# A change to a kernel

A Trainium2 kernel in Tile. Each change is traced through the code before it is run; then its result is given, and at the end why.

## The inputs

From the reference program:

~~~python
D_MODEL = 1024
BATCH = 1
SEQ = 128
DEPTH = 1
DEC_BATCH = 1
DEC_SEQ = 256
PAST_LEN = 128
GRID_W = 64
N_DIR = 2
N_BRANCH = 3
N_ADA = 9
D_FF = 2816
CONV_K = 3
EPS = 1e-6
S5_WIDTH = 512
S5_GROUP = 16
S5_GROUPS = S5_WIDTH // S5_GROUP
S5_STATE = 64
SSD_WIDTH = 512
SSD_HEADDIM = 64
SSD_HEADS = SSD_WIDTH // SSD_HEADDIM
SSD_GROUPS = 2
SSD_STATE = 64
SSD_CHUNK = 128
SSD_CONV_DIM = SSD_WIDTH + 2 * SSD_GROUPS * SSD_STATE
DN_HEADS = 4
DN_DK = 128
DN_DV = 128
DN_QK = DN_HEADS * DN_DK
DN_V = DN_HEADS * DN_DV
DN_CHUNK = 64
DN_CONV_DIM = 2 * DN_QK + DN_V
IN_SEGMENTS = (S5_WIDTH, SSD_WIDTH, SSD_CONV_DIM, N_DIR * SSD_HEADS, DN_CONV_DIM, N_DIR * DN_HEADS, N_DIR * DN_HEADS, DN_V, N_BRANCH * D_MODEL)
IN_WIDTH = sum(IN_SEGMENTS)
IN_SPLITS = tuple(int(s) for s in np.cumsum(IN_SEGMENTS)[:-1])
kernel_name = 'hybrid_s5_ssd_deltanet_diffusion_step'
~~~

The reference program's inputs, by name, type and shape:

~~~text
x_prompt: float32 [1, 128, 1024]
x_sample: float32 [1, 256, 1024]
state_s5_re: float32 [1, 1, 2, 32, 64]
state_s5_im: float32 [1, 1, 2, 32, 64]
state_ssd: float32 [1, 1, 2, 8, 64, 64]
state_dn: float32 [1, 1, 2, 4, 128, 128]
c: float32 [1, 1024]
c_ctx: float32 [1024]
ada_w: float32 [1, 1024, 9216]
ada_b: float32 [1, 9216]
norm_g: float32 [1, 3, 1024]
ffn_wi: float32 [1, 2, 1024, 5632]
ffn_wo: float32 [1, 2, 2816, 1024]
w_in: float32 [1, 1024, 6944]
s5_lam_re: float32 [1, 2, 32, 64]
s5_lam_im: float32 [1, 2, 32, 64]
s5_log_dt: float32 [1, 2, 32]
s5_b_re: float32 [1, 2, 32, 64, 16]
s5_b_im: float32 [1, 2, 32, 64, 16]
s5_c_re: float32 [1, 2, 32, 16, 64]
s5_c_im: float32 [1, 2, 32, 16, 64]
s5_d: float32 [1, 512]
s5_glu: float32 [1, 2, 512, 1024]
ssd_conv_w: float32 [1, 3, 768]
ssd_conv_b: float32 [1, 768]
ssd_dt_bias: float32 [1, 2, 8]
ssd_a_log: float32 [1, 2, 8]
ssd_d: float32 [1, 8]
ssd_norm_g: float32 [1, 512]
ssd_w_out: float32 [1, 512, 1024]
dn_conv_w: float32 [1, 3, 1536]
dn_dt_bias: float32 [1, 2, 4]
dn_a_log: float32 [1, 2, 4]
dn_norm_g: float32 [1, 128]
dn_w_out: float32 [1, 512, 1024]
w_out: float32 [1, 1024, 1024]
final_norm_g: float32 [1024]
~~~

## The kernel

This version passes the check below. Parts that the changes do not touch are left out, as marked.

~~~python
from contextlib import ExitStack
import numpy as np
import concourse.bass as bass
import concourse.tile as tile
from concourse import mybir
from concourse._compat import with_exitstack
from concourse.masks import make_identity
F32 = mybir.dt.float32
FR = mybir.dt.float32r
I32 = mybir.dt.int32
BF16 = mybir.dt.bfloat16
AF = mybir.ActivationFunctionType
ALU = mybir.AluOpType
AX = mybir.AxisListType
PSUM = bass.MemoryType.PSUM
DRAM = bass.MemoryType.DRAM
P = 128
D = 1024
KD = 8
T = 384
TC = 128
DFF = 2816
NF = 22
NH = 11
EPS = 1e-6
# ... lines 26 to 29 left out
RAWB = 3
HLB = 2
NW4 = 3
NSG = 2
NPM = 2
GK = ()
NSC = 0
NEARLY = (0, 0, 2, 1, 2)
NYF = 3
ROOT = True
# ... lines 40 to 42 left out
NPS = 2
NPC = 1
CHPS = "BCBA"
NAR = 6
VSEC = (2, 3, 4, 8)
TSEC = (5, 6, 7)
TW = T + 2
HALVES = ((0, 0, TC), (1, TC, T))
SMALL_SHAPES = {
# ... lines 52 to 55 left out
SMALL = list(SMALL_SHAPES)
NFIRST = 3
def pack(inp):
# ... lines 59 to 66 left out
    rows = aw[:, :, list(VSEC)]
# ... lines 68 to 87 left out
    def two(s, d):
        r = np.concatenate([s[0, 0], d[0, 0], s[0, 1], d[0, 1]])
        return c(np.broadcast_to(r, (P, 24)))
# ... lines 91 to 107 left out
    o["dmask"] = c(np.tile(np.eye(32, 16, dtype=np.float32), (4, 1)))
# ... lines 109 to 120 left out
    o["id64"] = c(np.tile(np.eye(64, dtype=np.float32), (2, 1)))
    o["eye16"] = c(np.broadcast_to(np.eye(16, dtype=np.float32).reshape(256), (P, 256)))
    small = [o.pop(n).reshape(P, -1) for n in SMALL]
# ... lines 124 to 127 left out
def tile_hybrid(ctx: ExitStack, tc: tile.TileContext, a, o):
    nc = tc.nc
    V, S, G, PE = nc.vector, nc.scalar, nc.gpsimd, nc.tensor
    const = ctx.enter_context(tc.tile_pool(name="const", bufs=1))
    wst = ctx.enter_context(tc.tile_pool(name="wst", bufs=1))
    tmp = ctx.enter_context(tc.tile_pool(name="tmp", bufs=2))
    small = ctx.enter_context(tc.tile_pool(name="small", bufs=2))
    b6 = ctx.enter_context(tc.tile_pool(name="b6", bufs=NB6))
    psd = ctx.enter_context(tc.tile_pool(name="psd", bufs=3, space=PSUM))
    psm = ctx.enter_context(tc.tile_pool(name="psm", bufs=3, space=PSUM))
    def psD(shape):
        return psd.tile(shape, F32, name="ps_d", tag="ps_d")
    def psA(shape):
        return psm.tile(shape, F32, name="ps_m", tag="ps_m", bufs=NPM)
    def psB(shape):
        return psm.tile(shape, F32, name="ps_s", tag="ps_s", bufs=NPS)
    def psC(shape):
        return psm.tile(shape, F32, name="ps_c", tag="ps_c", bufs=NPC)
    ident = const.tile([P, P], F32, name="ident")
    make_identity(nc, ident)
    ones = const.tile([P, P], F32, name="ones")
    G.memset(ones, 1.0)
    acc = small.tile([P, T], F32, name="acc", tag="acc", bufs=1)
    xv = [t[:, q] for t in (b6.tile([P, 4, T], F32, name="x1", tag="b6") for _ in range(2)) for q in range(4)]
    for m in range(KD):
        nc.sync.dma_start(out=xv[m], in_=a["x"][:, m, :])
    sv, smalls = {}, []
    for q, names in enumerate((SMALL[:NFIRST], SMALL[NFIRST:])):
        t = const.tile([P, sum(int(np.prod(SMALL_SHAPES[n])) for n in names)], F32, name=f"smalls{q}")
        smalls.append(t)
        at = 0
# ... lines 159 to 170 left out
    c32 = const.tile([P, KD, 32], F32, name="c32")
    G.memset(c32, 0.0)
    S.activation(c32[:, :, 0:2], cond, AF.Silu)
    mod = const.tile([P, 72, 2], F32, name="mod")
    def big(nm, shape=(3, 512)):
        t = b6.tile([P, 4 * TW], F32, name=nm, tag="b6")[:, 0:1536]
        if len(shape) == 2:
            return t.rearrange("p (a b) -> p a b", b=shape[1])
        return t.rearrange("p (a b c) -> p a b c", b=shape[1], c=shape[2])
    def blocks(nm, n, dt=F32):
        out = []
        while len(out) < n:
            t = b6.tile([P, 4, T], dt, name=nm, tag="b6")
            out += [t[:, q] for q in range(min(4, n - len(out)))]
        return out
    def ada_first(ap, n):
        pt = psm.tile([P, 512], F32, name="ps_m", tag="ps_m", bufs=NPM)
        for q in range(4):
            raw = ap.tile([P, 2, 512], F32, name="araw1", tag="araw", bufs=NAR)
# ... lines 190 to 195 left out
        rows = ap.tile([P, 512], F32, name="arows", tag="arows", bufs=1)
        S.copy(rows, pt)
        pt2 = psm.tile([P, 4, 4, 32], F32, name="ps_m", tag="ps_m", bufs=NPM)
        for b in range(4):
            PE.transpose(pt2[:, b].rearrange("p g r -> p (g r)"), rows[:, b * P:b * P + P], ident)
        t = small.tile([P, 2, 2, 2], F32, name="at", tag="at")
# ... lines 202 to 206 left out
    def ada_cols(s, rowp):
        for n in range(4):
            pt = psD([P, 256])
            for h in range(2):
                raw = wst.tile([P, 4, 256], F32, name="wraw", tag="wraw", bufs=RAWB)
# ... lines 212 to 221 left out
            t = small.tile([P, 2, 2], F32, name="at3", tag="at3")
# ... lines 223 to 226 left out
    def ada_rest(ap, secs, after=None, bufs=NAR):
        cb = ap.tile([P, 2, D], F32, name="cb")
# ... lines 229 to 232 left out
        for s in secs:
            t = small.tile([P, KD, 2], F32, name="at2", tag="at2")
            for b in range(KD):
                raw = ap.tile([P, D], F32, name="araw", tag="araw", bufs=bufs)
                nc.sync.dma_start(out=raw, in_=a["ada2"][VSEC.index(s), b])
                for e in range(2):
                    junk = ap.tile([P, D], BF16, name="ajunk", tag="ajunk", bufs=1)
# ... lines 240 to 243 left out
    def msec(s):
        return mod[:, 8 * s:8 * s + 8, :]
    def split_w(dram, nk, w=P, into=None):
        raw = wst.tile([P, nk, w], F32, name="wraw", tag="wraw", bufs=RAWB)
        nc.sync.dma_start(out=raw, in_=dram)
        hi, lo = into or (wst.tile([P, nk, w], FR, name=n, tag=n, bufs=HLB) for n in ("whi", "wlo"))
        S.copy(hi, raw)
        V.tensor_tensor(lo, raw, hi.bitcast(F32), op=ALU.subtract)
        return hi, lo
    def mm3(pt, w, xh, xl, k0, nk, start, stop):
        hi, lo = w
        for k in range(nk):
            PE.matmul(pt, hi[:, k, :], xh[k0 + k], start=start and k == 0, stop=False)
            PE.matmul(pt, hi[:, k, :], xl[k0 + k], start=False, stop=False)
            PE.matmul(pt, lo[:, k, :], xh[k0 + k], start=False, stop=stop and k == nk - 1)
    def rsqrt(y, x, root=False):
        t = small.tile(list(x.shape), F32, name="rsq", tag=f"rsq{x.shape[-1]}_{len(x.shape)}")
# ... lines 261 to 266 left out
        h = small.tile(list(x.shape), F32, name="rsh", tag=f"rsh{x.shape[-1]}_{len(x.shape)}")
        V.tensor_scalar(h, x, -0.5, None, op0=ALU.mult)
        for _ in range(1 if root else 3):
# ... lines 270 to 272 left out
    def sq_add(acc, xv, m):
        if m == 0:
            S.activation(acc, xv[0], AF.Square)
            return
        s = tmp.tile([P, T], F32, name="sq", tag="t384", bufs=NT3)
        S.activation(s, xv[m], AF.Square)
        V.tensor_tensor(acc, acc, s, op=ALU.add)
    def rstd_bcast(acc, width, copy=True, ps=None, rest=(), root=False):
# ... lines 281 to 285 left out
        r = small.tile([P, 3], F32, name="rs", tag="rs")
        V.tensor_scalar(r, st, 1.0 / width, EPS, op0=ALU.mult, op1=ALU.add)
        y = small.tile([P, 3], F32, name="ry", tag="ry")
# ... lines 289 to 294 left out
        rb = small.tile([P, T], F32, name="rb", tag="rb", bufs=1)
        S.copy(rb, pb)
        return rb
    def mod_scale(n, ks=slice(0, KD), r=None):
        r = small.tile([P, KD, 2], F32, name="mscale", tag="mscale") if r is None else r
        V.scalar_tensor_tensor(r[:, ks], msec(3 * n + 1)[:, ks], 1.0,
                               ng[:, n, ks].unsqueeze(2).to_broadcast([P, ks.stop - ks.start, 2]),
                               op0=ALU.add, op1=ALU.mult)
        return r
    def scaled(n):
        sc, sh = mod_scale(n), msec(3 * n)
        parts = [[b6.tile([P, 4, TW], FR, name=nm, tag="b6") for _ in range(2)] for nm in ("xh", "xl")]
# ... lines 307 to 309 left out
        xh, xl = ([t[k // 4][:, k % 4] for k in range(KD)] for t in parts)
        def step(xv, k):
            for e, s0, s1 in HALVES:
                S.activation(xh[k][:, s0:s1], xv[k][:, s0:s1], AF.Identity, scale=sc[:, k, e:e + 1])
                V.scalar_tensor_tensor(xl[k][:, s0:s1], xv[k][:, s0:s1], sc[:, k, e:e + 1],
                                       xh[k][:, s0:s1].bitcast(F32), op0=ALU.mult, op1=ALU.subtract)
        return xh, xl, sc, step
    def modnorm(rb, sc, xv, n, sections=None):
        hh, hl = blocks("hh", KD, FR), blocks("hl", KD, FR)
        sh = msec(3 * n)
        for k in range(KD):
# ... lines 321 to 323 left out
            t = tmp.tile([P, T], F32, name="nt", tag="t384", bufs=NT3)
# ... lines 325 to 332 left out
    def shifts(pt):
        t = small.tile([P, 2], F32, name="shc", tag="shc", bufs=4)
        V.tensor_copy(t, pt[:, T:TW])
        return t
    def ffn(f, xv, hh, hl, fill, rb=None, done=None, early=(), fill2=None):
        early = list(early)
        tw = T if rb is None else TW
        for part in range(2):
            gh, gl = blocks("gh", NH, FR), blocks("gl", NH, FR)
            for j in range(NH):
# ... lines 343 to 347 left out
                sa = tmp.tile([P, T], F32, name="sa", tag="t384", bufs=NT3)
                g = tmp.tile([P, T], F32, name="g", tag="t384", bufs=NT3)
# ... lines 350 to 366 left out
            if part == 0:
                gate = small.tile([P, KD, 2], F32, name="gate", tag="gate")
                V.tensor_scalar(gate, msec(2 if f == 0 else 8), 0.5, None, op0=ALU.mult)
            for m in range(KD):
                py = psd.tile([P, T], F32, name="ps_d", tag="ps_d")
# ... lines 372 to 380 left out
                if part == 1:
                    if m == 0:
                        acc = small.tile([P, T], F32, name="acc", tag="acc", bufs=1)
# ... lines 384 to 388 left out
    dram = ctx.enter_context(tc.tile_pool(name="dram", bufs=1, space=DRAM))
    dX = dram.tile([KD, P, T], F32, name="dX")
    dS = dram.tile([8, P, 2, 4, P], F32, name="dS")
    dE = dram.tile([8, P, 2, 2, 2, P], F32, name="dE")
    dK = dram.tile([4, 2, 4, 32, 240], F32, name="dK")
    dU = dram.tile([512, 8, 48], F32, name="dU")
    dL = dram.tile([2, 3, 4, P, 64], F32, name="dL")
    dI = dram.tile([2, 2, 3, 4, P, 64], F32, name="dI")
    dM = dram.tile([KD, 3, P, T], F32, name="dM")
    dZ = dram.tile([3, P, 512], F32, name="dZ")
    mu = const.tile([P, 2, 2, 32], F32, name="mu")
    def cmul(eng, out_r, out_i, xr, xi, yr, yi, t1, t2, neg_i=False):
        eng.tensor_tensor(out_r, xr, yr, op=ALU.mult)
        eng.tensor_tensor(t1, xi, yi, op=ALU.mult)
        eng.tensor_tensor(out_r, out_r, t1, op=ALU.subtract)
        eng.tensor_tensor(out_i, xr, yi, op=ALU.mult)
        eng.tensor_tensor(t2, xi, yr, op=ALU.mult)
        if neg_i:
            eng.scalar_tensor_tensor(out_i, out_i, -1.0, t2, op0=ALU.mult, op1=ALU.subtract)
        else:
            eng.tensor_tensor(out_i, out_i, t2, op=ALU.add)
    def s5_params(sp, after):
        lre, lim = sv["s5lam_re"], sv["s5lam_im"]
        n = [0]
        def t32():
            n[0] += 1
            return sp.tile([P, 32], F32, name=f"s5t{n[0]}")
        dt, mag, th, nn, rr, ab, sn, cs = (t32() for _ in range(8))
        S.activation(dt, sv["s5dt"], AF.Exp)
        V.tensor_tensor(mag, lre, dt, op=ALU.mult)
        S.activation(mag, mag, AF.Exp)
        V.tensor_tensor(th, lim, dt, op=ALU.mult)
        big = 12582912.0
# ... lines 422 to 435 left out
        pw = sp.tile([P, 2, 10, 32], F32, name="pw")
# ... lines 437 to 440 left out
        ta = sp.tile([P, 4, 32], F32, name="pwa")
        tb = sp.tile([P, 4, 32], F32, name="pwb")
# ... lines 443 to 447 left out
        V.tensor_scalar(mu[:, 1, 0], pw[:, 1, 8], -1.0, None, op0=ALU.mult)
        V.tensor_copy(mu[:, 1, 1], pw[:, 0, 8])
        den, t1, t2, cr, ci, lm = (t32() for _ in range(6))
        V.tensor_tensor(den, lre, lre, op=ALU.mult)
        V.tensor_tensor(t1, lim, lim, op=ALU.mult)
        V.tensor_tensor(den, den, t1, op=ALU.add)
# ... lines 454 to 456 left out
        V.tensor_tensor(cr, lm, lre, op=ALU.mult)
        V.tensor_tensor(t1, li, lim, op=ALU.mult)
        V.tensor_tensor(cr, cr, t1, op=ALU.add)
        V.tensor_tensor(cr, cr, den, op=ALU.mult)
        V.tensor_tensor(ci, li, lre, op=ALU.mult)
        V.tensor_tensor(t2, lm, lim, op=ALU.mult)
        V.tensor_tensor(ci, ci, t2, op=ALU.subtract)
        V.tensor_tensor(ci, ci, den, op=ALU.mult)
        bb = sp.tile([P, 2, 32, 32], F32, name="bb")
        G.memset(bb, 0.0)
        braw = sp.tile([P, 2, 32, 16], F32, name="braw")
        V.tensor_copy(braw[:, 0, 0, 0:1], after[:, 0:1])
        nc.sync.dma_start(out=braw, in_=a["s5b"])
        craw = sp.tile([P, 2, 32, 16], F32, name="craw")
        V.tensor_copy(craw[:, 0, 0, 0:1], after[:, 0:1])
        nc.sync.dma_start(out=craw, in_=a["s5c"])
        b12 = sp.tile([P, 1280], F32, name="tt", tag="tt")
# ... lines 474 to 476 left out
        pq = sp.tile([P, 2, 10, 32], F32, name="pq")
        pb = sp.tile([P, 2, 8, 32], F32, name="pb")
# ... lines 479 to 483 left out
    def s5_tables(sp, b, bb, craw, pq, pb):
        g0 = 4 * b
        gs = slice(g0, g0 + 4)
        E = sp.tile([P, 2, 4, 10, 16], F32, name="tE", bufs=1)
        B = sp.tile([P, 2, 4, 8, 16], F32, name="tB", bufs=1)
        def pv(t, ri, n):
            return t[:, ri, :, gs].rearrange("p k g -> p g k").unsqueeze(3).to_broadcast([P, 4, n, 16])
        def cv(t, ri, n):
            return t[:, ri, gs, 0:16].unsqueeze(2).to_broadcast([P, 4, n, 16])
        def outer(dst, co, pq, n):
            t = sp.tile([P, 1280], F32, name="tt", tag="tt")[:, 0:128 * n].rearrange("p (r g k i) -> p r g k i", r=2, g=4, i=16)
            for ri in range(2):
                V.tensor_tensor(dst[:, ri], cv(co, 0, n), pv(pq, ri, n), op=ALU.mult)
                V.tensor_tensor(t[:, ri], cv(co, 1, n), pv(pq, ri, n), op=ALU.mult)
            V.tensor_tensor(dst[:, 0], dst[:, 0], t[:, 1], op=ALU.subtract)
            return t
        t = outer(E, craw, pq, 10)
        V.scalar_tensor_tensor(E[:, 1], E[:, 1], -1.0, t[:, 0], op0=ALU.mult, op1=ALU.subtract)
        for j in range(2):
            for ri in range(2):
                nc.sync.dma_start(out=dE[2 * (b % 4) + j, :, b // 4, ri],
                                  in_=E[:, ri, 2 * j:2 * j + 2, 1:9, :].rearrange("p g k o -> p g (k o)"))
        yield
        t = outer(B, bb, pb, 8)
        V.tensor_tensor(B[:, 1], B[:, 1], t[:, 0], op=ALU.add)
        st = sp.tile([P, 2, 4, P], F32, name="tS", bufs=1)
        for ri in range(2):
            pt = psm.tile([P, 4, P], F32, name="ps_m", tag="ps_m", bufs=NPM)
            for g in range(4):
                PE.transpose(pt[:, g], B[:, ri, g].rearrange("p s i -> p (s i)"), ident)
            S.copy(st[:, ri], pt)
        nc.sync.dma_start(out=dS[b], in_=st)
        pf = psm.tile([P, P], F32, name="ps_m", tag="ps_m", bufs=NPM)
        pr = psm.tile([P, P], F32, name="ps_m", tag="ps_m", bufs=NPM)
        for ri in range(2):
            for g in range(4):
                for pt, r0, k0 in ((pf, 0, 0), (pr, 64, 2)):
                    PE.matmul(pt[32 * g:32 * g + 32, :], bb[r0:r0 + 64, ri, g0 + g, :],
                              E[r0:r0 + 64, ri, g, k0:k0 + 8, :].rearrange("p k o -> p (k o)"),
                              start=ri == 0, stop=ri == 1, tile_position=(r0, 32 * g))
        kc = sp.tile([P, 240], F32, name="tK", bufs=2)
        S.copy(kc[:, 0:128], pr)
        V.tensor_tensor(kc[:, 112:128], kc[:, 112:128], pf[:, 0:16], op=ALU.add)
        V.scalar_tensor_tensor(kc[:, 112:128], sv["dmask"], sv["s5d"][:, b:b + 1], kc[:, 112:128],
                               op0=ALU.mult, op1=ALU.add)
        S.copy(kc[:, 128:240], pf[:, 16:128])
        nc.sync.dma_start(out=dK[b % 4, b // 4].rearrange("g i c -> (g i) c"), in_=kc)
        yield
    tri, lev, id64 = sv["tri"], sv["lev"], sv["id64"]
    LE, GE, GT, LT = (tri[:, n, :] for n in range(4))
    INCL, STRICT = (LE, GE), (GT, LT)
    def dense_in(blk, hh, hl, tw=T, ps=psD):
        pt = ps([P, tw])
        mm3(pt, split_w(a["win"][blk], KD), hh, hl, 0, KD, True, True)
        return pt
    def unscaled(dst, pt, rb):
        n = dst.shape[0]
        V.tensor_tensor(dst, pt[0:n, 0:T], rb[0:n], op=ALU.mult)
        b = shifts(pt)
        for e, s0, s1 in HALVES:
            S.activation(dst[:, s0:s1], dst[:, s0:s1], AF.Identity, bias=b[0:n, e:e + 1])
    def scalars(mp, xh, xl, rb):
        pt = psB([P, TW])
        mm3(pt, split_w(a["wsm"], KD), xh, xl, 0, KD, True, True)
        row = mp.tile([32, T], F32, name="smrow")
        unscaled(row, pt, rb)
        p2 = psm.tile([P, 3, 32], F32, name="ps_m", tag="ps_m", bufs=NPM)
        for x in range(3):
            PE.transpose(p2[:, x, :], row[:, x * P:x * P + P], ident[0:32, 0:32])
        z, e, r, z2, p, da = (mp.tile([P, 3, 24], F32, name=f"sm{n}") for n in "zerypd")
        V.tensor_tensor(z, p2[:, :, 0:24], sv["dtb"].unsqueeze(1).to_broadcast([P, 3, 24]), op=ALU.add)
        V.scalar_tensor_tensor(e, z, -1.0, z, op0=ALU.mult, op1=ALU.min)
        S.activation(e, e, AF.Exp)
        beta = mp.tile([P, 3, 8], F32, name="beta")
        S.activation(beta, p2[:, :, 24:32], AF.Exp, scale=-1.0)
        nal = mp.tile([P, 24], F32, name="nal")
        S.activation(nal, sv["alog"], AF.Exp)
        V.tensor_scalar(beta, beta, 1.0, None, op0=ALU.add)
        V.reciprocal(beta, beta)
        V.tensor_scalar(r, e, 2.0, None, op0=ALU.add)
        V.reciprocal(r, r)
        V.tensor_tensor(e, e, r, op=ALU.mult)
        V.tensor_tensor(z2, e, e, op=ALU.mult)
# ... lines 567 to 569 left out
        V.scalar_tensor_tensor(p, p, 1.0, e, op0=ALU.add, op1=ALU.mult)
        V.tensor_scalar(z, z, 0.0, None, op0=ALU.max)
        sp = mp.tile([P, 3, 24], F32, name="spl")
        V.scalar_tensor_tensor(sp, p, 2.0, z, op0=ALU.mult, op1=ALU.add)
        V.scalar_tensor_tensor(da, sp, -1.0, nal.unsqueeze(1).to_broadcast([P, 3, 24]), op0=ALU.mult, op1=ALU.mult)
        pe = psm.tile([P, 3, 2, 3, 12], F32, name="ps_m", tag="ps_m", bufs=NPM)
        for d in range(2):
            dd = da[:, :, 12 * d:12 * d + 12]
            for kind, m in enumerate((INCL[d], STRICT[d], ones)):
                PE.matmul(pe[:, kind, d], m, dd, start=True, stop=True)
        E = mp.tile([P, 3, 2, 3, 12], F32, name="Eexp")
        S.activation(E.rearrange("p a b c d -> p (a b c d)"), pe.rearrange("p a b c d -> p (a b c d)"), AF.Exp)
        return sp, da, beta, E
    def conv(wk, t2, pt, blk, bias, dst=None, rb=None):
        w = sv["cw"][:, blk, :]
        ur = t2("ur", None)[:, 0:T]
        if rb is None:
            S.copy(ur, pt)
        else:
            unscaled(ur, pt, rb)
        cv = wk.tile([P, T], F32, name="cv", tag="sgate", bufs=NSG)
        V.tensor_scalar(cv, ur, w[:, 1:2], None, op0=ALU.mult)
        lat_i = ur[:, TC:T].rearrange("p (r c) -> p r c", c=64)
        lat_o = cv[:, TC:T].rearrange("p (r c) -> p r c", c=64)
        for tap, (o0, o1, i0, i1) in ((0, (1, None, 0, -1)), (2, (0, -1, 1, None))):
            ws = w[:, tap:tap + 1]
            oc, ic = cv[:, 0:TC][:, o0:o1], ur[:, 0:TC][:, i0:i1]
            V.scalar_tensor_tensor(oc, ic, ws, oc, op0=ALU.mult, op1=ALU.add)
            ol, il = lat_o[:, :, o0:o1], lat_i[:, :, i0:i1]
            V.scalar_tensor_tensor(ol, il, ws, ol, op0=ALU.mult, op1=ALU.add)
        dst = cv if dst is None else dst
        S.activation(dst, cv, AF.Silu, bias=bias if bias is not None else 0.0)
        return dst
    def transposes(srcs, ps=None):
        pt = ps([P, len(srcs), P]) if ps else psm.tile([P, len(srcs), P], F32, name="ps_m", tag="ps_m", bufs=NPM)
        for n, s in enumerate(srcs):
            PE.transpose(pt[:, n, :], s, ident)
        return pt
    def bc(v, shape, axis):
        return v.unsqueeze(axis).to_broadcast(shape)
    def mixer(es, xv, acc, xh, xl, sc):
        mp = es.enter_context(tc.tile_pool(name="mp", bufs=1))
        wk = es.enter_context(tc.tile_pool(name="wk", bufs=1))
        def t2(nm, shape=(4, P), dt=F32):
            t = wk.tile([P, 512], dt, name=nm, tag="t2", bufs=NT2)
            return t if shape is None else t.rearrange("p (a b) -> p a b", b=shape[1])
        def t1(nm):
            return wk.tile([P, 4, 64], F32, name=nm, tag="t1", bufs=NT1)
        def t3(nm, dt=F32):
            return tmp.tile([P, T], dt, name=nm, tag="t384", bufs=NT3)
        def w4(nm):
            return wk.tile([P, 2, 4, P], F32, name=nm, tag="w4", bufs=NW4)
        def weave(*gens):
            live = list(gens)
            while live:
                for g in list(live):
                    if next(g, live) is live:
                        live.remove(g)
        def chain(*gens):
            for g in gens:
                yield from g
        def beside(*gens):
            live = list(gens)
            while live:
                for g in list(live):
                    if next(g, live) is live:
                        live.remove(g)
                    else:
                        yield
        X3 = [slice(x * P, x * P + P) for x in range(3)]
        H2 = [slice(0, 64), slice(64, P)]
        pts = [dense_in(m, xh, xl, TW) for m in range(2)]
        rb = rstd_bcast(acc, D)
        for m in range(4):
            pt = pts[m] if m < 2 else dense_in(m, xh, xl, TW, psD if m < 3 else psC)
            ur = t2("ur", None)[:, 0:T]
            V.tensor_tensor(ur, pt[:, 0:T], rb, op=ALU.mult)
            bu = shifts(pt)
            us = wk.tile([P, 8, 48], F32, name="us", tag="sgate", bufs=NSG)
            for e, s0, s1 in HALVES:
                S.activation(us[:, :, s0 // 8:s1 // 8], ur[:, s0:s1].rearrange("p (c s) -> p s c", s=8),
                             AF.Identity, bias=bu[:, e:e + 1])
            nc.sync.dma_start(out=dU[m * P:m * P + P], in_=us)
        hh, hl = modnorm(rb, sc, xv, 1)
        sp, da, beta, E = scalars(mp, xh, xl, rb)
        E1, E2, E3 = (E[:, n] for n in range(3))
        strict = mp.tile([P, 2, P], FR, name="strict")
        S.copy(strict, tri[:, 2:4])
        dahl = mp.tile([P, 2, 3, 24], F32, name="dahl")
        V.tensor_copy(dahl[:, 0].bitcast(FR), da)
        V.tensor_tensor(dahl[:, 1], da, dahl[:, 0], op=ALU.subtract)
        UU = big("UU", (32, 48))
        du = dU.rearrange("(g i) s c -> s i g c", i=16)
        for s in range(8):
            nc.sync.dma_start(out=UU[16 * s:16 * s + 16], in_=du[s])
        Ss = [big("Ss", (2, 16, 48)) for q in range(2)]
        def chunk_inputs(b):
            sw = w4("sw")
            nc.sync.dma_start(out=sw, in_=dS[b])
            pt = psB([P, 2, 4, 48])
            for ri in range(2):
                for g in range(4):
                    PE.matmul(pt[:, ri, g], sw[:, ri, g], UU[:, 4 * b + g], start=True, stop=True)
            dst = Ss[b // 4][:, :, 4 * (b % 4):4 * (b % 4) + 4]
            S.copy(dst[0:64], pt[0:64])
            S.copy(dst[64:128, :, :, 0:16], pt[64:128, :, :, 15::-1])
            S.copy(dst[64:128, :, :, 16:48], pt[64:128, :, :, 47:15:-1])
        ktok, vtok = big("ktok", (3, 4, P)), big("vtok", (3, 4, P))
        qtok = big("qtok", (3, 4, P))
        ss = mp.tile([P, 2, 3, 4], F32, name="ssqk")
        for which, tokt in ((1, ktok), (0, qtok), (2, vtok)):
            for m in range(4):
                if which == 1 and m < NSC:
                    raw = conv(wk, t2, dense_in(10 + 4 * which + m, xh, xl, TW, psB), 6 + 4 * which + m, None, rb=rb)
                else:
                    raw = conv(wk, t2, dense_in(10 + 4 * which + m, hh, hl), 6 + 4 * which + m, None)
                pt = transposes([raw[:, X3[x]] for x in range(3)])
                S.copy(tokt[:, :, m], pt)
                if which < 2:
                    sq = raw
                    S.activation(sq, pt.rearrange("p a b -> p (a b)"), AF.Square)
                    V.tensor_reduce(ss[:, which, :, m], sq.rearrange("p (a b) -> p a b", b=P), axis=AX.X, op=ALU.add)
                if which == 0:
                    chunk_inputs(2 * m)
                    chunk_inputs(2 * m + 1)
        V.tensor_scalar(ss, ss, EPS, None, op0=ALU.add)
        rq = mp.tile([P, 2, 3, 4], F32, name="rqk")
        rsqrt(rq.rearrange("p a b c -> p (a b c)"), ss.rearrange("p a b c -> p (a b c)"))
        V.tensor_scalar(rq[:, 0], rq[:, 0], float(128.0 ** -0.5), None, op0=ALU.mult)
        qT, kT = big("qT", (4, T)), big("kT", (4, T))
        for which, tokt, dst in ((1, ktok, kT), (0, qtok, qT)):
            for x in range(3):
                eng = V if which else G
                eng.tensor_tensor(tokt[:, x], tokt[:, x], bc(rq[:, which, x], [P, 4, P], 2), op=ALU.mult)
                pt = transposes([tokt[:, x, m] for m in range(4)])
                S.copy(dst[:, :, X3[x]], pt)
        for j in range(31):
            x0 = j if j in range(1, 16) else 16 + j
            nx = 2 if 0 < j < 16 else 1
            cur = slice(x0, x0 + 17, 16) if nx == 2 else slice(x0, x0 + 1)
            prv = slice(x0 - 1, x0 + 16, 16) if nx == 2 else slice(x0 - 1, x0)
            for q, eng in enumerate((V, G)):
                gs = slice(16 * q, 16 * q + 16)
                t = [wk.tile([P, 2, 2, 16], F32, name=f"sc{q}{w}", tag=f"sc{q}{w}", bufs=2) for w in range(2)]
                for w in range(2):
                    hv = sv["s5h"][:, w:w + 1, gs] if j == 0 else Ss[q][:, w, :, prv].rearrange("p g x -> p x g")
                    eng.tensor_tensor(t[w][:, 0:nx], bc(mu[:, w, :, gs], [P, nx, 2, 16], 1),
                                      bc(hv, [P, nx, 2, 16], 2), op=ALU.mult)
                eng.tensor_tensor(t[0][:, 0:nx], t[0][:, 0:nx], t[1][:, 0:nx], op=ALU.add)
                sv_ = Ss[q][:, :, :, cur].rearrange("p r g x -> p x r g")
                eng.tensor_tensor(sv_, sv_, t[0][:, 0:nx], op=ALU.add)
        hfin = mp.tile([P, 2, 32], F32, name="hfin")
        for q in range(2):
            S.copy(hfin[:, :, 16 * q:16 * q + 16], Ss[q][:, :, :, 15])
        nc.sync.dma_start(out=o["s5"], in_=hfin)
        xtok = mp.tile([P, 3, 8, 64], F32, name="xtok")
        for m in range(4):
            raw = conv(wk, t2, dense_in(4 + m, hh, hl), m, sv["cb"][:, m:m + 1])
            pt = transposes([raw[:, X3[x]] for x in range(3)])
            S.copy(xtok.rearrange("p x h c -> p x (h c)")[:, :, m * P:m * P + P], pt)
        bT, cT = mp.tile([P, T], F32, name="bT"), mp.tile([P, T], F32, name="cT")
        conv(wk, t2, dense_in(8, hh, hl), 4, sv["cb"][:, 4:5], bT)
        conv(wk, t2, dense_in(9, hh, hl), 5, sv["cb"][:, 5:6], cT)
        btok = mp.tile([P, 3, P], F32, name="btok")
        S.copy(btok, transposes([bT[:, X3[x]] for x in range(3)]))
        def segments(x, c0, ps):
            pt = ps([P, 4, P])
            for d in range(2):
                for w in range(2):
                    A = t2("Atri", dt=FR)
                    G.tensor_tensor(A, bc(INCL[d], [P, 4, P], 1), bc(dahl[:, w, x, 12 * d + c0:12 * d + c0 + 4], [P, 4, P], 2),
                                    op=ALU.mult)
                    PE.matmul(pt.rearrange("p h i -> p (h i)"), strict[:, d], A.rearrange("p h i -> p (h i)"),
                              start=d + w == 0, stop=d + w == 2)
            s_ = t2("seg")
            S.activation(s_, pt, AF.Exp)
            return s_
        def silu2(pt, dst):
            th = wk.tile([P, T], F32, name="th", tag="sgate", bufs=NSG)[:, 0:dst.shape[-1]]
            S.activation(th, pt, AF.Tanh, scale=0.5)
            V.scalar_tensor_tensor(dst, th, 1.0, pt, op0=ALU.add, op1=ALU.mult)
        for n in range(2):
            pp = [psd.tile([P, 256], F32, name="ps_d", tag="ps_d") for _ in range(3)]
            for half in range(2):
                hi, lo = split_w(a["wz"][n, half], 4, w=256)
                for x in range(3):
                    for k in range(4):
                        kk = 4 * half + k
                        PE.matmul(pp[x], hh[kk][:, X3[x]], hi[:, k], start=kk == 0, stop=False)
                        PE.matmul(pp[x], hl[kk][:, X3[x]], hi[:, k], start=False, stop=False)
                        PE.matmul(pp[x], hh[kk][:, X3[x]], lo[:, k], start=False, stop=kk == 7)
            for x in range(3):
                zt = wk.tile([P, 256], F32, name="zt", tag="sgate", bufs=NSG)
                silu2(pp[x], zt)
                nc.sync.dma_start(out=dZ[x, :, 256 * n:256 * n + 256], in_=zt)
        hdn = wk.tile([P, 8, P], F32, name="hdn")
        nc.sync.dma_start(out=hdn, in_=a["hdn"])
        aT, Lc, Lo = {}, {}, {}
        nbt = mp.tile([P, 3, 8], F32, name="nbt")
        V.tensor_scalar(nbt, beta, -1.0, None, op0=ALU.mult)
        for x in range(3):
            sgb = []
            aT2 = wk.tile([P, 2, 4, P], F32, name="aT", tag="aT", bufs=3)
            aT[x, 0], aT[x, 1] = aT2[:, 0], aT2[:, 1]
            both = segments(x, 8, psA)
            for d in range(2):
                sb = t2("segb")
                G.tensor_tensor(sb, both, bc(nbt[:, x, 4 * d:4 * d + 4], [P, 4, P], 2), op=ALU.mult)
                seg = t2("segd") if d == 0 else both
                G.tensor_tensor(seg, both, bc(INCL[d], [P, 4, P], 1), op=ALU.mult)
                sgb.append((seg, sb))
                Lc[x, d] = t1("Lc")
                Lo[x, d] = wk.tile([P, 4, 64], F32, name="Lo", tag="Lo", bufs=6)
            for hp in range(2):
                hs = slice(2 * hp, 2 * hp + 2)
                pt = psA([P, 2, 2, P])
                for h in range(2):
# ... lines 787 to 789 left out
                for d in range(2):
                    seg, sb = sgb[d]
                    ro, co = (H2[0], H2[1]) if d == 0 else (H2[1], H2[0])
                    V.tensor_tensor(aT[x, d][:, hs], pt[:, :, 1], seg[:, hs], op=ALU.mult)
                    for r_ in H2:
                        V.tensor_tensor(Lc[x, d][r_, hs], pt[r_, :, 0, r_], sb[r_, hs, r_], op=ALU.mult)
                    V.tensor_tensor(Lo[x, d][ro, hs], pt[ro, :, 0, co], sb[ro, hs, co], op=ALU.mult)
            for d in range(2):
                nc.sync.dma_start(out=dL[d, x].rearrange("h p c -> p h c"), in_=Lc[x, d])
        def blk(t, d, b4):
            v = t[d].rearrange("x h (b r) c -> (x h b) r c", b=2)
            return v[:, 16 * b4:16 * b4 + 16, 16 * b4:16 * b4 + 16]
        def inv16(d):
            U = t1("U16").rearrange("p a (b c) -> p (a b) c", c=16)[0:96]
            W = t1("W16").rearrange("p a (b c) -> p (a b) c", c=16)[0:96]
            V.tensor_copy(W, sv["eye16"][0:96].rearrange("p (a b) -> p a b", b=16))
            for b4 in range(4):
                nc.sync.dma_start(out=U[24 * b4:24 * b4 + 24], in_=blk(dL, d, b4))
            for j in range(14, -1, -1) if d == 0 else range(1, 16):
                c = slice(j + 1, 16) if d == 0 else slice(0, j)
                n = c.stop - c.start
                t = t1("T16").rearrange("p a (b c) -> p (a b) c", c=16)[0:96]
                V.tensor_tensor(t[:, 0:n, 0:n], bc(U[:, j, c], [96, n, n], 1),
                                W[:, c, c].rearrange("p k c -> p c k"), op=ALU.mult)
                V.tensor_reduce(W[:, j, c], t[:, 0:n, 0:n], axis=AX.X, op=ALU.add)
                yield
            WT = t1("W16").rearrange("p a (b c) -> p (a b) c", c=16)[0:96]
            G.tensor_copy(WT, W.rearrange("p a b -> p b a"))
            for n, w in enumerate((W, WT)):
                for b4 in range(4):
                    nc.sync.dma_start(out=blk(dI[n], d, b4), in_=w[24 * b4:24 * b4 + 24])
        Hc = []
        for q in range(2):
            hc = big("Hc", (2, 16, 48))
            S.copy(hc[0:64, :, :, 1:48], Ss[q][0:64, :, :, 0:47])
            S.copy(hc[64:128, :, :, 0:15], Ss[q][64:128, :, :, 14::-1])
            S.copy(hc[64:128, :, :, 16:47], Ss[q][64:128, :, :, 46:15:-1])
            h0 = sv["s5h"][:, :, 16 * q:16 * q + 16]
            for r_, z0, i0 in ((H2[0], 0, 16), (H2[1], 15, 47)):
                G.memset(hc[r_, :, :, z0:z0 + 1], 0.0)
                G.tensor_copy(hc[r_, :, :, i0], h0[r_])
            Hc.append(hc)
        gsh, gsl = blocks("gsh", 4, FR), blocks("gsl", 4, FR)
        dk = dK.rearrange("b q g i c -> b i (q g) c")
        for j in range(8):
            ew = w4("ew").rearrange("p q (r g) c -> p q r g c", r=2)
            nc.sync.dma_start(out=ew, in_=dE[j])
            if j % 2 == 0:
                tw = w4("tw")
                for s in range(8):
                    nc.sync.dma_start(out=tw[16 * s:16 * s + 16].rearrange("p q g c -> p (q g) c"),
                                      in_=dk[j // 2, 0:16, :, 16 * (7 - s):16 * (7 - s) + P])
                pt = psB([P, 4, P])
            for g in range(2):
                G4 = 2 * j + g
                for n in range(3):
                    for q in range(2):
                        lh = UU[:, 16 * q + G4] if n == 0 else Hc[q][:, n - 1, G4]
                        rh = tw[:, q, 2 * (j % 2) + g] if n == 0 else ew[:, q, n - 1, g]
                        PE.matmul(pt[64 * q:64 * q + 48, 2 * (j % 2) + g], lh, rh, start=n == 0, stop=n == 2)
            if j % 4 == 0:
                ysb = b6.tile([P, 8, 8, 16], F32, name="ysb", tag="b6")
                G.memset(ysb, 0.0)
            if j % 2 == 1:
                for q in range(2):
                    r_ = slice(64 * q, 64 * q + 48)
                    S.copy(ysb[r_, :, 2 * (j - 1) % 8:2 * (j - 1) % 8 + 4].rearrange("p t g o -> p g t o"),
                           pt[r_].rearrange("p g (t o) -> p g t o", o=16))
            if j % 4 == 3:
                gt = [t3("gt") for _ in range(2)]
# ... lines 860 to 868 left out
        def gate(n, m):
            s_ = wk.tile([P, T], F32, name="sgate", tag="sgate", bufs=NSG)
            S.activation(s_, dense_in(22 + KD * n + m, hh, hl), AF.Tanh, scale=0.5)
            return s_
        def br(n, m, xh, xl):
            pt = psd.tile([P, T], F32, name="ps_d", tag="ps_d")
            mm3(pt, split_w(a["wbr"][m, n], 4), xh, xl, 0, 4, True, True)
            return pt
        def gates():
            cols = chain(*(ada_cols(s, lambda: wk.tile([P, 256], F32, name="arow")) for s in TSEC))
            for n in (2, 1):
                for m in range(KD):
                    nc.sync.dma_start(out=dM[m, n], in_=gate(n, m))
                    next(cols, None)
                    yield
            for m in range(KD):
                next(cols, None)
                sg = gate(0, m)
                yield
                s_ = wk.tile([P, T], F32, name="sgate", tag="sgate", bufs=NSG)
                S.activation(s_, br(1, m, gsh, gsl), AF.Tanh, scale=0.5)
                G.tensor_scalar(s_, s_, 0.5, 0.5, op0=ALU.mult, op1=ALU.add)
                V.scalar_tensor_tensor(sg, sg, 1.0, s_, op0=ALU.add, op1=ALU.mult)
# ... lines 892 to 895 left out
        def every(n, g, steps):
            for _ in range(steps):
                next(g)
                yield from (None,) * n
        dense = gates()
        weave(inv16(0), inv16(1), every(3, dense, 5))
        def mm64(dst, lh, rh):
            for h in range(4):
                for r_ in H2:
                    PE.matmul(dst[r_, h], lh[r_, h], rh[r_, h] if len(rh.shape) == 3 else rh[r_], start=True, stop=True)
        def inverse(x, d, ps):
            ro, co = (H2[0], H2[1]) if d == 0 else (H2[1], H2[0])
# ... lines 908 to 912 left out
            YF = wk.tile([P, 4, P], F32, name="YF", tag="YF", bufs=NYF)
            G.memset(YF, 0.0)
            Y = t1("Y")
            nc.sync.dma_start(out=Y, in_=dI[0, d, x].rearrange("h p c -> p h c"))
            X = t1("X16")
            nc.sync.dma_start(out=X, in_=dI[1, d, x].rearrange("h p c -> p h c"))
            for lvl in range(2):
# ... lines 920 to 927 left out
                XN = t1("X16")
                V.tensor_tensor(XN, X, pd[:, 0], op=ALU.add)
                if lvl == 0:
                    YN = t1("YN")
                    V.tensor_tensor(YN, Y, pd[:, 1], op=ALU.add)
                    Y = YN
                else:
                    for r_ in H2:
                        V.tensor_tensor(YF[r_, :, r_], Y[r_], pd[r_, 1], op=ALU.add)
                X = XN
                yield
# ... lines 939 to 949 left out
            return YF
        oacc = big("oacc", (3, 4, P))
        YFs = {}
        def inverses(ps, *units):
            for x, d in units:
                YFs[x, d] = yield from inverse(x, d, ps)
        def dn_unit(x, d, first, lat, update, ps):
# ... lines 957 to 959 left out
            YF = YFs[x, d]
            r = vtok[:, x]
            Sd = hdn[:, 4 * d:4 * d + 4]
            if lat:
# ... lines 964 to 966 left out
                r = t2("rt")
                V.tensor_tensor(r, pk, bc(E1[:, d, x, 8:12], [P, 4, P], 2), op=ALU.mult)
                V.tensor_tensor(r, vtok[:, x], r, op=ALU.subtract)
                yield
# ... lines 971 to 973 left out
                qs = t2("qs")
                V.tensor_tensor(qs, pq_, bc(E1[:, d, x, 8:12], [P, 4, P], 2), op=ALU.mult)
                if not first:
                    G.tensor_tensor(oacc[:, x], oacc[:, x], qs, op=ALU.add)
# ... lines 978 to 1023 left out
        def ssd_intra(x, ps):
            py = ps([P, 8, 64])
            for g in range(2):
                W = [t2("Wdt") for _ in range(2)]
                for d in range(2):
                    gm = wk.tile([P, P], F32, name="gm", tag="gm", bufs=2)
# ... lines 1030 to 1041 left out
        def ssd_state(x, d, lat, update, ps):
# ... lines 1043 to 1049 left out
            if update:
                de = small.tile([P, 8], F32, name="de", tag="de")
# ... lines 1052 to 1068 left out
        def dn_out(x, ps):
# ... lines 1070 to 1072 left out
            so = small.tile([P, 4], F32, name="so", tag="so")
            V.tensor_reduce(so, sq, axis=AX.X, op=ALU.add)
            V.tensor_scalar(so, so, 1.0 / 128, EPS, op0=ALU.mult, op1=ALU.add)
            sr = small.tile([P, 4], F32, name="sr", tag="sr")
# ... lines 1077 to 1082 left out
        def ssd_out(x, ps):
# ... lines 1084 to 1088 left out
            so = small.tile([P, 1], F32, name="so1", tag="so1")
            S.activation(sq, y, AF.Square, accum_out=so)
            V.tensor_scalar(so, so, 0.25 / 512, EPS, op0=ALU.mult, op1=ALU.add)
            sr = small.tile([P, 1], F32, name="sr1", tag="sr1")
# ... lines 1093 to 1109 left out
        def reload(n, m):
            t = t2("re", None)[:, 0:T]
            nc.sync.dma_start(out=t, in_=dM[m, n])
            return t
# ... lines 1114 to 1132 left out
        hdng = mp.tile([P, 1], F32, name="hdng")
# ... lines 1134 to 1147 left out
        acc = small.tile([P, T], F32, name="acc", tag="acc", bufs=1)
        gate2 = small.tile([P, KD, 2], F32, name="gate", tag="gate")
        V.tensor_scalar(gate2, msec(5), 0.5, None, op0=ALU.mult)
# ... lines 1151 to 1153 left out
        for m in range(KD):
            xo = t3("xo")
            nc.sync.dma_start(out=xo, in_=dX[m])
            py = psd.tile([P, T], F32, name="ps_d", tag="ps_d")
# ... lines 1158 to 1164 left out
    with tc.tile_pool(name="s5p", bufs=1) as s5pool:
        for m in range(KD):
            sq_add(acc, xv, m)
        rb = rstd_bcast(acc, D, ps=psB)
        ada_first(s5pool, 0)
        early = []
        def weights(n):
            for _ in range(n):
                n = len(early)
                into = [b6.tile([P, KD, P], FR, name=nm, tag="b6") for nm in ("whi", "wlo")] if n > 1 else None
                early.append(split_w(a["wi"][0, n // 2, n % 2], KD, into=into))
        def sections(n):
            weights(NEARLY[n])
            if n > 0:
                ada_first(s5pool, n)
        hh, hl = modnorm(rb, small.tile([P, KD, 2], F32, name="mscale", tag="mscale"), xv, 0, sections)
        nc.sync.dma_start(out=smalls[1], in_=a["small1"])
        weights(NEARLY[4])
        zr = s5pool.tile([P, 256], F32, name="zr")
# ... lines 1184 to 1187 left out
        def all_tables():
            for b in range(8):
                yield from s5_tables(s5pool, b, *tabs)
        tables = all_tables()
        def fill(m, g):
            if m < 8 or 11 <= m < 19:
                next(rest, None)
            if m not in (0, 5, 9, 11, 16, 20):
                next(tables, None)
        def fill2(part, m):
            if part == 0:
                next(rest, None)
        parts = []
        def done(xv, m, _):
            if m == 0:
                parts.extend(scaled(1))
            nc.sync.dma_start(out=dX[m], in_=xv[m])
            parts[3](xv, m)
# ... lines 1206 to 1208 left out
    warm, sqs = small.tile([P, 1], F32, name="warm"), []
    def done(xv, m, acc):
        if m == 0:
            S.activation(warm, acc[:, 0:1], AF.Sqrt)
        elif m == KD - 1:
            sqs.append(tmp.tile([P, T], F32, name="sq", tag="t384", bufs=NT3))
            S.activation(sqs[0], xv[m], AF.Square)
    with tc.tile_pool(name="lastp", bufs=1) as lastp:
        last = []
        def fill(m, g):
            if m == 0:
                last.append(ada_rest(lastp, (8,), g, 3))
            else:
                next(last[0], None)
# ... lines 1223 to 1227 left out
OUTS = {"y": (P, KD, T), "s5": (P, 2, 32), "ssd": (P, 2, 256), "dn": (P, 8, P)}
def kernel(**inputs):
# ... lines 1230 to 1233 left out
    a = {n: nc.dram_tensor(f"in_{n}_dram", v.shape, mybir.dt.from_np(v.dtype), kind="ExternalInput").ap()
         for n, v in arrays.items()}
    o = {n: nc.dram_tensor(f"out_{n}_dram", s, F32, kind="ExternalOutput").ap() for n, s in OUTS.items()}
# ... lines 1237 to 1247 left out
~~~

## The check

Each version is built for the chip and then run in the instruction-level simulator with its race detector on. The run must end, and the outputs must be finite and agree with the reference within bounds. A version can fail by a data race, a semaphore race, a deadlock, NaN or inf, wrong values, a read of memory that it has not written, or a refusal by the build. The simulator fills memory that was never written with NaN and refuses most reads of bytes that still belong to an earlier tile. Tile gives a tile its slot at its first write; tiles of one tag take their slots in the order in which the code first writes them, while other ready work may be reordered; a deadlock over slots is found when the kernel is built.

## Change 1, to the kernel above

~~~diff
--- before.py
+++ after.py
@@ -580,23 +580,24 @@
         E = mp.tile([P, 3, 2, 3, 12], F32, name="Eexp")
         S.activation(E.rearrange("p a b c d -> p (a b c d)"), pe.rearrange("p a b c d -> p (a b c d)"), AF.Exp)
         return sp, da, beta, E
-    def conv(wk, t2, pt, blk, bias, dst=None, rb=None):
+    def conv(wk, ur, pt, blk, bias, dst=None, rb=None):
         w = sv["cw"][:, blk, :]
-        ur = t2("ur", None)[:, 0:T]
+        rows = lambda v: v.rearrange("p (r c) -> p r c", c=64)
+        mid = ur[:, :, 1:65]
+        cv = wk.tile([P, T], F32, name="cv", tag="sgate", bufs=NSG)
         if rb is None:
-            S.copy(ur, pt)
+            S.copy(mid, rows(pt))
+            S.activation(cv, pt, AF.Identity, scale=w[:, 1:2])
         else:
-            unscaled(ur, pt, rb)
-        cv = wk.tile([P, T], F32, name="cv", tag="sgate", bufs=NSG)
-        V.tensor_scalar(cv, ur, w[:, 1:2], None, op0=ALU.mult)
-        lat_i = ur[:, TC:T].rearrange("p (r c) -> p r c", c=64)
-        lat_o = cv[:, TC:T].rearrange("p (r c) -> p r c", c=64)
-        for tap, (o0, o1, i0, i1) in ((0, (1, None, 0, -1)), (2, (0, -1, 1, None))):
-            ws = w[:, tap:tap + 1]
-            oc, ic = cv[:, 0:TC][:, o0:o1], ur[:, 0:TC][:, i0:i1]
-            V.scalar_tensor_tensor(oc, ic, ws, oc, op0=ALU.mult, op1=ALU.add)
-            ol, il = lat_o[:, :, o0:o1], lat_i[:, :, i0:i1]
-            V.scalar_tensor_tensor(ol, il, ws, ol, op0=ALU.mult, op1=ALU.add)
+            V.tensor_tensor(mid, rows(pt[:, 0:T]), rows(rb), op=ALU.mult)
+            b = shifts(pt)
+            for e, r0, r1 in ((0, 0, 2), (1, 2, 6)):
+                S.activation(mid[:, r0:r1], mid[:, r0:r1], AF.Identity, bias=b[:, e:e + 1])
+            S.activation(rows(cv), mid, AF.Identity, scale=w[:, 1:2])
+        S.copy(ur[:, 0, 65:66], ur[:, 1, 1:2])
+        S.copy(ur[:, 1, 0:1], ur[:, 0, 64:65])
+        for tap in (0, 2):
+            V.scalar_tensor_tensor(rows(cv), ur[:, :, tap:tap + 64], w[:, tap:tap + 1], rows(cv), op0=ALU.mult, op1=ALU.add)
         dst = cv if dst is None else dst
         S.activation(dst, cv, AF.Silu, bias=bias if bias is not None else 0.0)
         return dst
@@ -636,6 +637,11 @@
                         live.remove(g)
                     else:
                         yield
+        pads = [mp.tile([P, 6, 66], F32, name="ur") for _ in range(2)]
+        for t in pads:
+            for c in (0, 65):
+                V.memset(t[:, :, c:c + 1], 0.0)
+        urs = (pads[n % 2] for n in range(18))
         X3 = [slice(x * P, x * P + P) for x in range(3)]
         H2 = [slice(0, 64), slice(64, P)]
         pts = [dense_in(m, xh, xl, TW) for m in range(2)]
@@ -662,7 +668,7 @@
         du = dU.rearrange("(g i) s c -> s i g c", i=16)
         for s in range(8):
             nc.sync.dma_start(out=UU[16 * s:16 * s + 16], in_=du[s])
-        Ss = [big("Ss", (2, 16, 48)) for q in range(2)]
+        Ss = [big("Ss", (32, 48)) for ri in range(2)]
         def chunk_inputs(b):
             sw = w4("sw")
             nc.sync.dma_start(out=sw, in_=dS[b])
@@ -670,19 +676,20 @@
             for ri in range(2):
                 for g in range(4):
                     PE.matmul(pt[:, ri, g], sw[:, ri, g], UU[:, 4 * b + g], start=True, stop=True)
-            dst = Ss[b // 4][:, :, 4 * (b % 4):4 * (b % 4) + 4]
-            S.copy(dst[0:64], pt[0:64])
-            S.copy(dst[64:128, :, :, 0:16], pt[64:128, :, :, 15::-1])
-            S.copy(dst[64:128, :, :, 16:48], pt[64:128, :, :, 47:15:-1])
+            for ri in range(2):
+                dst = Ss[ri][:, 4 * b:4 * b + 4]
+                S.copy(dst[0:64], pt[0:64, ri])
+                S.copy(dst[64:128, :, 0:16], pt[64:128, ri, :, 15::-1])
+                S.copy(dst[64:128, :, 16:48], pt[64:128, ri, :, 47:15:-1])
         ktok, vtok = big("ktok", (3, 4, P)), big("vtok", (3, 4, P))
         qtok = big("qtok", (3, 4, P))
         ss = mp.tile([P, 2, 3, 4], F32, name="ssqk")
         for which, tokt in ((1, ktok), (0, qtok), (2, vtok)):
             for m in range(4):
                 if which == 1 and m < NSC:
-                    raw = conv(wk, t2, dense_in(10 + 4 * which + m, xh, xl, TW, psB), 6 + 4 * which + m, None, rb=rb)
+                    raw = conv(wk, next(urs), dense_in(10 + 4 * which + m, xh, xl, TW, psB), 6 + 4 * which + m, None, rb=rb)
                 else:
-                    raw = conv(wk, t2, dense_in(10 + 4 * which + m, hh, hl), 6 + 4 * which + m, None)
+                    raw = conv(wk, next(urs), dense_in(10 + 4 * which + m, hh, hl), 6 + 4 * which + m, None)
                 pt = transposes([raw[:, X3[x]] for x in range(3)])
                 S.copy(tokt[:, :, m], pt)
                 if which < 2:
@@ -708,28 +715,26 @@
             nx = 2 if 0 < j < 16 else 1
             cur = slice(x0, x0 + 17, 16) if nx == 2 else slice(x0, x0 + 1)
             prv = slice(x0 - 1, x0 + 16, 16) if nx == 2 else slice(x0 - 1, x0)
-            for q, eng in enumerate((V, G)):
-                gs = slice(16 * q, 16 * q + 16)
-                t = [wk.tile([P, 2, 2, 16], F32, name=f"sc{q}{w}", tag=f"sc{q}{w}", bufs=2) for w in range(2)]
-                for w in range(2):
-                    hv = sv["s5h"][:, w:w + 1, gs] if j == 0 else Ss[q][:, w, :, prv].rearrange("p g x -> p x g")
-                    eng.tensor_tensor(t[w][:, 0:nx], bc(mu[:, w, :, gs], [P, nx, 2, 16], 1),
-                                      bc(hv, [P, nx, 2, 16], 2), op=ALU.mult)
-                eng.tensor_tensor(t[0][:, 0:nx], t[0][:, 0:nx], t[1][:, 0:nx], op=ALU.add)
-                sv_ = Ss[q][:, :, :, cur].rearrange("p r g x -> p x r g")
-                eng.tensor_tensor(sv_, sv_, t[0][:, 0:nx], op=ALU.add)
+            t = [wk.tile([P, 2, 2, 32], F32, name=f"sc{w}", tag=f"sc{w}", bufs=2) for w in range(2)]
+            for w in range(2):
+                hv = sv["s5h"][:, w:w + 1, :] if j == 0 else Ss[w][:, :, prv].rearrange("p g x -> p x g")
+                V.tensor_tensor(t[w][:, 0:nx], bc(mu[:, w], [P, nx, 2, 32], 1), bc(hv, [P, nx, 2, 32], 2), op=ALU.mult)
+            V.tensor_tensor(t[0][:, 0:nx], t[0][:, 0:nx], t[1][:, 0:nx], op=ALU.add)
+            for ri in range(2):
+                sv_ = Ss[ri][:, :, cur].rearrange("p g x -> p x g")
+                V.tensor_tensor(sv_, sv_, t[0][:, 0:nx, ri], op=ALU.add)
         hfin = mp.tile([P, 2, 32], F32, name="hfin")
-        for q in range(2):
-            S.copy(hfin[:, :, 16 * q:16 * q + 16], Ss[q][:, :, :, 15])
+        for ri in range(2):
+            S.copy(hfin[:, ri], Ss[ri][:, :, 15])
         nc.sync.dma_start(out=o["s5"], in_=hfin)
         xtok = mp.tile([P, 3, 8, 64], F32, name="xtok")
         for m in range(4):
-            raw = conv(wk, t2, dense_in(4 + m, hh, hl), m, sv["cb"][:, m:m + 1])
+            raw = conv(wk, next(urs), dense_in(4 + m, hh, hl), m, sv["cb"][:, m:m + 1])
             pt = transposes([raw[:, X3[x]] for x in range(3)])
             S.copy(xtok.rearrange("p x h c -> p x (h c)")[:, :, m * P:m * P + P], pt)
         bT, cT = mp.tile([P, T], F32, name="bT"), mp.tile([P, T], F32, name="cT")
-        conv(wk, t2, dense_in(8, hh, hl), 4, sv["cb"][:, 4:5], bT)
-        conv(wk, t2, dense_in(9, hh, hl), 5, sv["cb"][:, 5:6], cT)
+        conv(wk, next(urs), dense_in(8, hh, hl), 4, sv["cb"][:, 4:5], bT)
+        conv(wk, next(urs), dense_in(9, hh, hl), 5, sv["cb"][:, 5:6], cT)
         btok = mp.tile([P, 3, P], F32, name="btok")
         S.copy(btok, transposes([bT[:, X3[x]] for x in range(3)]))
         def segments(x, c0, ps):
@@ -819,15 +824,16 @@
                 for b4 in range(4):
                     nc.sync.dma_start(out=blk(dI[n], d, b4), in_=w[24 * b4:24 * b4 + 24])
         Hc = []
-        for q in range(2):
-            hc = big("Hc", (2, 16, 48))
-            S.copy(hc[0:64, :, :, 1:48], Ss[q][0:64, :, :, 0:47])
-            S.copy(hc[64:128, :, :, 0:15], Ss[q][64:128, :, :, 14::-1])
-            S.copy(hc[64:128, :, :, 16:47], Ss[q][64:128, :, :, 46:15:-1])
-            h0 = sv["s5h"][:, :, 16 * q:16 * q + 16]
+        for ri in range(2):
+            hc = big("Hc", (32, 48))
+            h0 = sv["s5h"][:, ri]
             for r_, z0, i0 in ((H2[0], 0, 16), (H2[1], 15, 47)):
-                G.memset(hc[r_, :, :, z0:z0 + 1], 0.0)
-                G.tensor_copy(hc[r_, :, :, i0], h0[r_])
+                S.activation(hc[r_, :, z0], ones[r_, 0:32], AF.Copy, scale=0.0)
+                S.copy(hc[r_, :, i0], h0[r_])
+            S.copy(hc[0:64, :, 1:16], Ss[ri][0:64, :, 0:15])
+            S.copy(hc[0:64, :, 17:48], Ss[ri][0:64, :, 16:47])
+            S.copy(hc[64:128, :, 0:15], Ss[ri][64:128, :, 14::-1])
+            S.copy(hc[64:128, :, 16:47], Ss[ri][64:128, :, 46:15:-1])
             Hc.append(hc)
         gsh, gsl = blocks("gsh", 4, FR), blocks("gsl", 4, FR)
         dk = dK.rearrange("b q g i c -> b i (q g) c")
@@ -844,7 +850,7 @@
                 G4 = 2 * j + g
                 for n in range(3):
                     for q in range(2):
-                        lh = UU[:, 16 * q + G4] if n == 0 else Hc[q][:, n - 1, G4]
+                        lh = UU[:, 16 * q + G4] if n == 0 else Hc[n - 1][:, 16 * q + G4]
                         rh = tw[:, q, 2 * (j % 2) + g] if n == 0 else ew[:, q, n - 1, g]
                         PE.matmul(pt[64 * q:64 * q + 48, 2 * (j % 2) + g], lh, rh, start=n == 0, stop=n == 2)
             if j % 4 == 0:
~~~

### Trace

1. The hunks, in order.
- `conv`: takes a padded tile `ur` of shape [P, 6, 66]; `mid = ur[:, :, 1:65]`; ScalarE writes `mid` and `cv` from PSUM `pt`; two one-column ScalarE copies; two VectorE taps over `ur[:, :, tap:tap + 64]`.
- `mixer`, top: `pads` is two tiles of pool `mp`, both `name="ur"`; VectorE memsets on columns 0 and 65; generator `urs` alternates them for 18 uses.
- `Ss`: two `b6` tiles, now indexed by `ri`, viewed (32, 48).
- `chunk_inputs`: six ScalarE copies from `ps_s` into `Ss[ri][:, 4*b:4*b+4]`; the conv calls take `next(urs)`.
- Scan loop: VectorE only, tags `sc0`, `sc1`, `bufs=2`, shape [P, 2, 2, 32]; `hfin` by `ri`; six further conv calls take `next(urs)`.
- `Hc`: indexed by `ri`; zeros by ScalarE `AF.Copy, scale=0.0` from `ones`; narrower copies.
- Matmul operand `lh` becomes `Hc[n - 1][:, 16 * q + G4]`.

2. Slots for `pads`. The pool is `mp = es.enter_context(tc.tile_pool(name="mp", bufs=1))`. The new line is `mp.tile([P, 6, 66], F32, name="ur") for _ in range(2)`, with no `tag` and no `bufs`. With no tag given, the name serves as the tag, so both tiles share tag "ur", and the tag has the pool's one slot. Compare the neighbours in the same pool: `name=f"sm{n}"` gives six distinct names, `bT` and `cT` have their own names, and in `const` the loop uses `name=f"smalls{q}"`. Where the equal names `"Ss"`, `"Hc"` and `"x1"` are live together the pool is `b6` with `bufs=NB6`. Question: must both pads be live at once?

3. Lifetimes of the pads. A slot is given at the first write. `pads[0]` is first written by `V.memset(t[:, :, 0:1], 0.0)` and takes the slot. `pads[1]` is first written by its own memset, which needs the slot, so it waits for the release of `pads[0]`, which follows all of that tile's accessors. Conv calls, n = 0 to 17: the loop over `which` and `m` makes 3 × 4 = 12, the `xtok` loop 4, `bT` and `cT` 2; the total of 18 matches `range(18)`, so the generator is not exhausted. `pads[0]` serves n = 0, 2, ..., 16; `pads[1]` serves n = 1, 3, ..., 17. The last accessor of `pads[0]` is therefore in the `bT` conv, n = 16.

4. Can conv 16 finish before conv 1 touches `pads[1]`? Follow the data dependencies, which no reordering can lift.
- Conv 16 is `dense_in(8, hh, hl)`. It writes a tile `cv` of `tag="sgate", bufs=NSG`, with `NSG = 2`. Tiles of one tag are first written in code order: cv0, cv1, cv2, cv3, and so on.
- cv1 is first written by `S.activation(cv, pt, AF.Identity, scale=w[:, 1:2])`. Its release needs the taps `V.scalar_tensor_tensor(rows(cv), ur[...], ...)`, which read `pads[1]`.
- cv2 uses `pads[0]` and can cycle through the other slot once cv0 is released.
- cv3 takes that slot and sticks for the same reason as cv1.
- cv4 has no slot. Its taps read `pads[0]`, so `pads[0]` cannot be released.
- PSUM closes the same way: `S.copy(mid, rows(pt))` of the odd convs cannot run, so their `ps_d` tiles (pool `psd`, `bufs=3`) stay held.

The cycle: release of `pads[0]` needs the taps of conv 4, which need an `sgate` slot, which needs the taps of conv 1 or 3, which need `pads[1]` to have a slot, which needs the release of `pads[0]`. It holds on every schedule, and a deadlock over slots is found when the kernel is built.

5. The conv arithmetic, with `NSC = 0`, so only the `rb is None` branch runs. T = 384 is 6 rows of 64; rows 0 and 1 are the 128 context tokens, rows 2 to 5 the grid rows. Tap 0 reads columns 0 to 63, the previous token; tap 2 reads columns 2 to 65, the next token. `S.copy(ur[:, 0, 65:66], ur[:, 1, 1:2])` gives token 63 its successor 64, and `S.copy(ur[:, 1, 0:1], ur[:, 0, 64:65])` gives token 64 its predecessor 63. Both are rewritten in each call. Every other pad column keeps the memset zero, matching the old edge slices. All 66 columns of all 6 rows are written before the taps. Both readers of `pt` are on ScalarE, so no second engine reads the bank. The values would be right with two slots.

6. `Ss` and the scan. Old group index 16q + 4(b % 4) + g with q = b // 4 equals 4b + g, the new index. For b = 7 the slice is 28:32, inside 32. Columns 0 to 47 are written on both partition halves. Trip j = 0: `x0 = 16`, `hv = s5h[:, w:w+1, :]`, shape [P, 1, 32]. Trip j = 1: `cur` = {1, 17}, `prv` = {0, 16}. Trip j = 15: `cur` = {15, 31}. Trip j = 30: `x0 = 46`, `prv` = 45. `t[0][:, 0:nx, ri]` has shape [P, nx, 32], the same as `sv_`. Both products read `prv` before the two adds write `cur`. All operands start at partition 0 in SBUF. Tags `sc0` and `sc1` take 2 × 2 × 512 bytes, equal to the old 4 × 2 × 256. `hfin[:, ri]` is [P, 32], as is its source.

7. `Hc`. Partitions 0 to 63: column 0 zero, 1 to 15 copied, 16 from `h0`, 17 to 47 from `Ss` columns 16 to 46, the same shift by one as before. Partitions 64 to 127: 0 to 14 copied, 15 zero, 16 to 46 copied (31 columns from `46:15:-1`), 47 from `h0`. Every column is written once. `ones` is set by `G.memset(ones, 1.0)`, and 1.0 × 0.0 is 0. `Hc[n - 1][:, 16 * q + G4]` at j = 7, g = 1, q = 1 is group 31, in range, with `ri = n - 1` as before. The shape entry of `s5h` and lines 860 to 868 are left out.

8. Space. `mp` grows by 6 × 66 × 4 = 1584 bytes, padded to 1600, per partition for the one slot; `NB6`, `NT2` and `NT1` are left out, so no total can be formed.

9. Weighing. Steps 5 to 7 show no fault in values or coverage. Steps 2 to 4 show two tiles under one name in a one-slot pool, used in alternation, with the `sgate` tag closing the cycle by conv 4. This is met at build time, ahead of any run. The forecast is a deadlock over the slot of tag "ur".

Verdict before the run: it deadlocks (chance of passing: 4 in 100).

### Result

The version deadlocked.

~~~text
DeadlockException: Deadlock detected!
Tile ur_3419 (needed by I-3422, InstMemset from kernel.py::643) is waiting for a slot of tag 'ur' (without tag= or offset=, a tile's tag is its name) of pool 'mp' (bufs=1); all of that tag's slots are held by ur_3418.
Tile YF_6530 (needed by I-6531, InstMemset from kernel.py::920) is waiting for a slot of tag 'YF' (without tag= or offset=, a tile's tag is its name) of pool 'wk' (bufs=3); all of that tag's slots are held by YF_5965, YF_5986, YF_6509.
Tile de_7016 (needed by I-7017, InstTensorTensor from kernel.py::1058) is waiting for a slot of tag 'de' (without tag= or offset=, a tile's tag is its name) of pool 'small' (bufs=2); all of that tag's slots are held by de_6299, de_6372.
Tile ps_d_3952 (needed by I-3959, InstMatmult from kernel.py::256) is waiting for a slot of tag 'ps_d' (without tag= or offset=, a tile's tag is its name) of pool 'psd' (bufs=3); all of that tag's slots are held by ps_d_3814, ps_d_3860, ps_d_3906.
Tile whi_4115 (needed by I-4117, InstTensorCopy from kernel.py::250) is waiting for a slot of tag 'whi' (without tag= or offset=, a tile's tag is its name) of pool 'wst' (bufs=2); all of that tag's slots are held by whi_3955, whi_4035.
Tile wraw_4317 (needed by I-4318, InstDMACopy from kernel.py::248) is waiting for a slot of tag 'wraw' (without tag= or offset=, a tile's tag is its name) of pool 'wst' (bufs=3); all of that tag's slots are held by wraw_4113, wraw_4193, wraw_4273.
Tile ps_s_4080 (needed by I-4081, InstMatmult from kernel.py::678) is waiting for a slot of tag 'ps_s' (without tag= or offset=, a tile's tag is its name) of pool 'psm' (bufs=2); all of that tag's slots are held by ps_s_4000, ps_s_4017.
Tile sw_4175 (needed by I-4176, InstDMACopy from kernel.py::674) is waiting for a slot of tag 'w4' of pool 'wk' (bufs=3); all of that tag's slots are held by sw_4078, sw_4095, sw_4158.
[cut]
~~~

## Trying a fix

Steps 2 to 4 already found this fault. The message's first line is theirs: ur_3419, the second pad, waits at its InstMemset for the one slot of tag 'ur' in pool 'mp' (bufs=1), held by ur_3418, the first pad. The message is cut.

~~~diff
--- before.py
+++ after.py
@@ -638,5 +638,5 @@
                     else:
                         yield
-        pads = [mp.tile([P, 6, 66], F32, name="ur") for _ in range(2)]
+        pads = [mp.tile([P, 6, 66], F32, name=f"ur{n}") for n in range(2)]
         for t in pads:
             for c in (0, 65):
~~~

Names ur0 and ur1 give each pad its own tag and slot, so the second memset no longer waits for the first pad's slot and the odd convs can run. The new risk is space: the pads together take 3200 bytes per partition with padding, 1600 more than the failing version, and the total cannot be formed from the printed lines. The other waits listed should follow from the first. Steps 5 to 7 found the values right, so a pass is likely. Chance of passing: 82 in 100.

The patched version passed the check.

The run confirms the repair: the patched version builds and agrees with the reference. The listed waits went with the first, and the 1600 further bytes per partition fit. It was not run on a chip, and no other hunk was tested alone. The patch cures the fault, adds no ordering and keeps the whole change; it gives up only that space. Keeping the one name and giving that tile call `bufs=2` would provide the same two slots; that form was not run.

## Why change 1 failed

The rule that decides the case is in the message: without `tag=` or `offset=`, a tile's tag is its name, so tiles made in a loop under one constant name share the pool's `bufs`, unless the tile call gives its own `bufs`. Here that is one slot for two tiles that must be live together.

In the kernel before the change, each conv took a fresh `t2("ur", None)` of `tag="t2"`, `bufs=NT2`, which no later conv used, so its slot could be released after that call. The pads instead stay in use across many convs.

On a chip. The build stops while the instructions are being ordered, so no program exists and nothing reaches a chip.

The trace in hindsight. Step 2 decided it, with the lifetimes in step 3; both are true.

Step 4 closed the cycle through `sgate`; the printed part of the message lists no `sgate` wait but shows `ps_d` full, which step 4 named as a second closure. The message is cut, so the `sgate` path is unconfirmed. At least one link of step 4 is false: cv2 cannot cycle through the other slot, because even with that slot its release would need its transposes, and their `ps_m` tile is first written only after that of conv 1, which is stuck. So cv3 does not take that slot. By the spacing of the `ps_d` numbers, 46 apart, the held tiles belong to convs 1, 2 and 3, and conv 4 is the one that waits. Step 4's PSUM closure names only the `ps_d` tiles of the odd convs, and convs 1 and 3 account for two of the three slots; the printed part of the message does not show why conv 2's tile is held too.

The patched version keeps the lines of steps 5 to 7, so values and coverage held in the simulator; the `rb` branch of `conv` is not run (`NSC = 0`). Step 7 left open the left-out shape of `s5h`. Step 8 formed no total; the patched version, with two slots, built.

To carry over. When a change creates several tiles in a loop for alternating use, check each tile's tag (its name if none is given) and that tag's `bufs` against the number of tiles live at once.
